# A change to a kernel

A Trainium2 kernel in raw Bass. Each change is traced through the code before it is run; then its result is given, and at the end why.

## The inputs

From the reference program:

~~~python
D_MODEL = 1024
BATCH = 1
SEQ = 1024
DEPTH = 1
MLA_HEADS = 8
MLA_Q_RANK = 384
MLA_KV_RANK = 256
MLA_NOPE = 128
MLA_ROPE = 64
MLA_V = 128
MLA_WIDTH = MLA_HEADS * MLA_V
RET_HEADS = 4
RET_QK = 256
RET_V = 512
RET_WIDTH = RET_HEADS * RET_V
RET_CHUNK = 128
ATTN_BLOCK = 128
ROPE_THETA = 10000.0
EPS = 1e-6
IN_SIZES = (MLA_Q_RANK, MLA_KV_RANK, MLA_ROPE, MLA_WIDTH,
            RET_HEADS * RET_QK, RET_HEADS * RET_QK, RET_WIDTH, RET_WIDTH,
            D_MODEL, D_MODEL)
IN_TOTAL = 384 + 256 + 64 + 1024 + 1024 + 1024 + 2048 + 2048 + 1024 + 1024
kernel_name = "hybrid_mla_retention_gated_block"
_drawn_inputs = setup_inputs
def setup_inputs(seed: int = 0) -> dict:
    key = jax.random.key(seed)
    ks = jax.random.split(key, 17)
    f32 = jnp.float32
    def w(k, shape, fan_in):
        return jax.random.normal(k, shape, f32) * (fan_in ** -0.5)
    def gain(k, shape):
        return 1.0 + 0.02 * jax.random.normal(k, shape, f32)
    x = jax.random.normal(ks[0], (BATCH, SEQ, D_MODEL), f32)
    c = jax.random.normal(ks[1], (BATCH, D_MODEL), f32)
    positions = (jnp.arange(SEQ, dtype=jnp.int32)[None, :]
                 + jax.random.randint(ks[2], (BATCH, 1), 0, 1024, dtype=jnp.int32))
    return {
        "x": x,
        "c": c,
        "positions": positions,
        "w_ada": w(ks[3], (DEPTH, D_MODEL, 3 * D_MODEL), D_MODEL),
        "b_ada": 0.02 * jax.random.normal(ks[4], (DEPTH, 3 * D_MODEL), f32),
        "g_pre": gain(ks[5], (DEPTH, D_MODEL)),
        "w_in": w(ks[6], (DEPTH, D_MODEL, IN_TOTAL), D_MODEL),
        "g_q": gain(ks[7], (DEPTH, MLA_Q_RANK)),
        "w_q_up": w(ks[8], (DEPTH, MLA_Q_RANK, MLA_HEADS * (MLA_NOPE + MLA_ROPE)), MLA_Q_RANK),
        "g_kv": gain(ks[9], (DEPTH, MLA_KV_RANK)),
        "w_kv_up": w(ks[10], (DEPTH, MLA_KV_RANK, MLA_HEADS * (MLA_NOPE + MLA_V)), MLA_KV_RANK),
        "g_ret": gain(ks[11], (DEPTH, RET_WIDTH)),
        "w_proj_mla": w(ks[12], (DEPTH, MLA_WIDTH, D_MODEL), MLA_WIDTH),
        "w_proj_ret": w(ks[13], (DEPTH, RET_WIDTH, D_MODEL), RET_WIDTH),
        "w_out": w(ks[14], (DEPTH, D_MODEL, D_MODEL), D_MODEL),
        "g_final": gain(ks[15], (D_MODEL,)),
    }
def setup_inputs(seed=0):
    import zlib
    import numpy as np
    out = dict(_drawn_inputs(seed))
    spreads = {}
    factors = {'b_ada': 2.751, 'g_pre': 4.631, 'g_q': 8.0, 'g_kv': 8.0, 'g_ret': 8.0, 'g_final': 2.849}
    for name, (base, spread) in spreads.items():
        noise = np.random.default_rng([zlib.crc32(name.encode()), seed]).standard_normal(out[name].shape)
        drawn = base * np.exp(spread * noise) if base else spread * noise
        out[name] = __import__('jax').numpy.asarray(drawn.astype(out[name].dtype))
    for name, factor in factors.items():
        out[name] = (out[name] * factor).astype(out[name].dtype)
    return out
~~~

## The kernel

This version passes the check below. Parts that the changes do not touch are left out, as marked.

~~~python
from contextlib import ExitStack
import numpy as np
import concourse.bass as bass
from concourse import mybir
F32 = mybir.dt.float32
F32R = mybir.dt.float32r
I32 = mybir.dt.int32
ALU = mybir.AluOpType
ACT = mybir.ActivationFunctionType
AX = mybir.AxisListType
P = 128
S = 1024
D = 1024
KD = D // P
NT = S // P
HALF = 512
EPS = 1e-6
Q_RANK, KV_RANK, ROPE = 384, 256, 64
KQ, KKV = Q_RANK // P, KV_RANK // P
H_MLA, NOPE, V_MLA = 8, 128, 128
# ... lines 21 to 31 left out
CC_FREQ_RET, CC_FREQ_MLA, CC_SIGN, CC_HALF_PI, CC_EPS = 0, 1, 2, 3, 4
# ... lines 33 to 44 left out
LAT_TILES = KQ + KKV + 1
# ... lines 46 to 52 stand in the diff
    SEQ += [UPS[n], ("g", n)]
# ... lines 54 to 59 left out
R_FILL = len(SEQ)
FILL_TILES = 16
# ... lines 62 to 79 stand in the diff
        def at(name, offset, shape, dt=F32):
# ... lines 81 to 85 left out
        def z(name, kb, shape, dt=F32):
            return at(name, int(Z + kb * KB), shape, dt)
# ... lines 88 to 111 left out
        self.split_stage = z("split_stage", 76, [P, 3, 2, S], F32R)
# ... lines 113 to 128 stand in the diff
        self.r_hi, self.r_lo = z("state_hi", 24, [P, 2, RET_V], F32R), z("state_lo", 28, [P, 2, RET_V], F32R)
        self.k_tok = z("k_tok", 32, [P, 2, RET_QK], F32R)
        self.inner = z("inner", 34, [P, P])
# ... lines 132 to 140 left out
        self.y_raw, self.y_hi, self.y_lo = [], [], []
        for z_set in range(SETS):
# ... lines 143 to 153 left out
        self.stage = small.sb("stage", [P, 2, HALF])
# ... lines 155 to 162 left out
        self.p = pools.enter_context(nc.psum_tensor("p_banks", [P, 8, HALF], F32))
        self.semaphores(sem)
        self.counts()
    def semaphores(self, sem):
# ... lines 167 to 197 left out
        self.evicted = sem("half_tile_evicted")
# ... lines 199 to 209 left out
        self.split_lo_ready = sem("split_lo_ready")
# ... lines 211 to 213 left out
        self.split_stored = [sem("split_stored_%d" % n) for n in range(3)]
        self.upv_summed = sem("upv_summed")
# ... lines 216 to 244 left out
        self.k_turned = sem("k_turned")
        self.k_hi_ready = sem("k_tok_hi_ready")
        self.k_lo_ready = sem("k_tok_lo_ready")
        self.inner_done = sem("inner_done")
        self.masked = sem("inner_masked")
# ... lines 250 to 257 left out
        self.ret_normed = sem("ret_normed")
# ... lines 259 to 266 stand in the diff
        self.t_loaded = [sem("merge_t_even_loaded"), sem("merge_t_odd_loaded")]
        self.merge_summed = sem("merge_summed")
        self.merge_step = sem("merge_step")
        self.merge_added = sem("merge_added")
# ... lines 271 to 284 left out
    def counts(self):
        self.filled = self.set_filled = 0
# ... lines 287 to 297 stand in the diff
            if kind not in "vrf":
# ... lines 299 to 307 left out
            elif kind in "abx":
                rot += 2
                self.free[r] = (self.rot_made, rot)
                if kind == "b" or kind == "x" and i % 2:
                    self.splits[r] = split
# ... lines 313 to 321 stand in the diff
                    summed += 1
                    self.done[r] = (self.summed, summed)
# ... lines 324 to 330 left out
        self.dense_evicted = evicted
# ... lines 332 to 337 left out
    def weight(self, r):
        a = self.a
        kind, i = SEQ[r]
        if kind == "k":
            return a["w_k_up"][i], KKV * P
# ... lines 343 to 349 stand in the diff
        return a["w_dense"][base[kind] + i], D
    def load_weight(self, sp, r):
        if r >= R_END:
            return
        if r >= RING:
            sp.wait_ge(self.w_lo_ready, r - RING + 1)
        src, width = self.weight(r)
        sp.dma_start(self.w_raw[:, r % RING, 0:width], src).then_inc(self.w_loaded[r % RING], 16)
    def split_weight(self, act, r):
# ... lines 359 to 361 left out
        if r >= RING:
            act.wait_ge(*self.done[r - RING])
# ... lines 364 to 366 left out
    def lower_weight(self, dve, r):
        if r >= R_END:
            return
        dve.wait_ge(self.w_hi_ready, r + 1)
        width = self.weight(r)[1]
        self.nc.vector.tensor_tensor(self.w_lo[:, r % RING, 0:width], self.w_raw[:, r % RING, 0:width],
                                     self.w_hi[:, r % RING, 0:width].bitcast(F32), ALU.subtract)\
# ... lines 374 to 387 stand in the diff
        return n - n // NT
    def sync(self, sp):
# ... lines 390 to 407 left out
        for r in range(R_V):
# ... lines 409 to 414 left out
            if r == LAT_TILES:
                sp.wait_ge(self.evicted, 2 * LAT_TILES)
# ... lines 417 to 419 left out
            if SEQ[r - 2] == ("b", 1):
                sp.wait_ge(self.rot_made, 8)
# ... lines 422 to 428 stand in the diff
                    if k >= 2:
# ... lines 430 to 435 left out
            elif kind == "b":
                for part in range(2):
                    self.store_split(sp, self.splits[r] + part, d["qr_hl"][i, part])
# ... lines 439 to 449 stand in the diff
            g, part = divmod(r - R_V, V_PARTS)
# ... lines 451 to 453 left out
            if r == R_V + 2:
                sp.wait_ge(self.gate_stored, 16)
                for n in range(3):
                    sp.wait_ge(self.split_stored[n], self.store_count[n])
# ... lines 458 to 464 stand in the diff
                    n = g * NT + tile
                    sp.wait_ge(self.v_lo_ready, n + 1)
                    sp.dma_start(d["v_ret"][g, tile], self.v_stage[:, n % 4, :, :].bitcast(F32))\
# ... lines 468 to 473 stand in the diff
    def store_halves(self, sp, dst, evicted):
        for half in range(2):
            sp.wait_ge(self.evicted, evicted - 1 + half)
            sp.dma_start(dst[:, half * HALF:(half + 1) * HALF], self.stage[:, half, :]).then_inc(self.stored[half], 16)
    def store_split(self, sp, s, dst):
        sp.wait_ge(self.split_lo_ready, s + 1)
        sp.dma_start(dst, self.split_stage[:, s % 3, :, :].bitcast(F32)).then_inc(self.split_stored[s % 3], 16)
    def store_turned(self, sp, s, pair):
        h, is_k = divmod(pair, 2)
        dst = self.d["qk"][h].rearrange("m p c -> p m c")
        for part in range(2):
            if is_k:
                sp.wait_ge(self.rot_added, 4 + 2 * pair + part + 1)
                col = (8 + part) * P
# ... lines 488 to 490 left out
            for low in range(2):
                col = (4 * is_k + 2 * low + part) * P
# ... lines 493 to 503 left out
                         d["qr_hl"][h // 4, q % 2][row:row + 32, q // 2, :]).then_inc(self.qk_loaded[s], 16)
# ... lines 505 to 511 stand in the diff
            sp.wait_ge(self.y_done, 4 * (h - 1))
        sp.dma_start(self.head_gate[:, h % 2, :], self.d["act_t"][h]).then_inc(self.head_gate_loaded[h % 2], 16)
    def sync_attention(self, sp):
        d = self.d
        units = 0
# ... lines 517 to 570 left out
    def load_t(self, sp, unit):
        z_set, part = divmod(unit, 2 * KD)
        tile, half = divmod(part, 2)
        if unit >= 2:
            sp.wait_ge(self.merge_added, unit - 1)
        sp.dma_start(self.merge_t[:, unit % 2, :],
                     self.d["act_t"][H_MLA + GATES + (KD if z_set else 0) + tile][:, half * HALF:(half + 1) * HALF])\
            .then_inc(self.t_loaded[unit % 2], 16)
    def sync_retention(self, sp):
        d = self.d
        sp.wait_ge(self.fill_summed, 2 * FILL_TILES)
# ... lines 582 to 604 stand in the diff
            sp.dma_start(d["y_ret"][4 * h:4 * h + 4].rearrange("a p n -> p a n")[:, :, m * P:(m + 1) * P],
# ... lines 606 to 623 stand in the diff
            self.load_weight(sp, R_MERGE + tile + RING + 1)
            for half in range(2):
                unit = 2 * tile + half
                if unit + 2 < 2 * SETS * KD:
                    self.load_t(sp, unit + 2)
            if tile == 2 * KD:
                sp.wait_ge(self.merge_summed, 4 * KD)
# ... lines 631 to 649 left out
        for done in self.out_stored:
            sp.wait_ge(done, 32 * NT // 2)
    def store_out(self, sp, n, half):
        cut = slice(half * HALF, (half + 1) * HALF)
# ... lines 654 to 657 left out
        for pair in range(2 + TURNS // 2):
# ... lines 659 to 662 left out
    def scalar(self, act):
# ... lines 664 to 672 left out
        for half in range(2):
# ... lines 674 to 703 left out
        for r in range(R_V):
# ... lines 705 to 707 left out
            elif kind in "qk":
# ... lines 709 to 718 stand in the diff
                for part in range(2):
                    act.wait_ge(self.rot_added, 2 * pair + part + 1)
# ... lines 721 to 751 left out
        for r in range(R_V, R_FILL):
            g, part = divmod(r - R_V, V_PARTS)
            if part == V_PARTS - 1:
# ... lines 755 to 763 stand in the diff
                                         scale=t["ret_cols"][:, n:n + 1]).then_inc(self.v_hi_ready, 1)
            self.split_weight(act, r + RING)
# ... lines 766 to 768 left out
    def evict(self, act, r, halves):
        act.wait_ge(*self.done[r])
        kind, i = SEQ[r]
        for half in range(2):
# ... lines 773 to 789 left out
    def split_hi(self, act, s, src, heads=False):
        if s < 3:
            act.wait_ge(self.consts_split, 3)
            act.wait_ge(self.roped, 5)
        else:
            act.wait_ge(self.split_stored[s % 3], self.stores_before[s])
        self.nc.scalar.activation(self.split_out(s, 0, heads), src, ACT.Copy).then_inc(self.split_hi_ready, 1)
    def scalar_attention(self, act):
        nc, p = self.nc, self.p
        units = 0
        for g in range(STEPS + 4):
            while units < self.units_after(self.fill_plan, g - 1):
                act.wait_ge(self.fill_summed, units + 1)
                act.wait_ge(self.stored[units % 2], 16 * (H_MLA + GATES + units // 2))
                nc.scalar.activation(self.stage[:, units % 2, :], p[:, 1 + units % 3, :], ACT.Tanh, scale=0.5)\
                    .then_inc(self.evicted, 1)
                if units % 2:
                    self.split_weight(act, R_FILL + units // 2 + RING)
                units += 1
            if g < STEPS:
# ... lines 810 to 815 stand in the diff
                                     p[:, 6:8, :].rearrange("p a n -> p (a n)")[:, 0:width], ACT.Exp,
                                     bias=self.neg_max[:, cell], accum_out=self.row_sum[:, cell]).then_inc(self.exp_done, 1)
            if g >= 4 and g % 2 == 0:
                pair = (g - 4) // 2
                act.wait_ge(self.y_done, pair + 1)
                if pair >= 2:
                    act.wait_ge(self.y_stored[pair % 2], 16 * (pair // 2))
# ... lines 823 to 834 left out
    def scalar_retention(self, act):
# ... lines 836 to 846 left out
        units = 0
        for n in range(CHUNK_STEPS):
# ... lines 849 to 862 left out
            nc.scalar.activation(self.out_n[:, s, :], p[:, 4, :], ACT.Identity, scale=self.ret_rstd[:, cell],
# ... lines 864 to 877 stand in the diff
                                  scale=self.t["cols"][:, COL_GRET + i - KD:COL_GRET + i - KD + 1])\
            .then_inc(self.set_hi_ready, 1)
# ... lines 880 to 882 left out
# ... lines 883 to 896 stand in the diff
                    self.split_out_weight(act, k - 1)
                act.wait_ge(self.merge_added, 2 * tile + 2)
# ... lines 899 to 916 left out
        col = (CC_FREQ_RET, CC_FREQ_MLA)[b]
        done = 7 * (1 - b)
# ... lines 919 to 924 left out
        for i, part in enumerate((TURN_1, TURN_2, TURN_3)):
# ... lines 926 to 928 left out
    def split_low(self, dve, s, src, heads=False):
        dve.wait_ge(self.split_hi_ready, s + 1)
        self.nc.vector.tensor_tensor(self.split_out(s, 1, heads), src, self.split_out(s, 0, heads).bitcast(F32),
                                     ALU.subtract).then_inc(self.split_lo_ready, 1)
    def rot_products(self, dve, r):
        kind, i = SEQ[r]
        first = kind == "a" or kind == "x" and i % 2 == 0
# ... lines 936 to 946 left out
        if kind in "ab":
# ... lines 948 to 950 left out
        for part in range(2):
            self.nc.vector.tensor_tensor(self.rot[:, part + (0 if first else 2), :], self.two_banks(r),
                                         tables[part if first else 1 - part], ALU.mult).then_inc(self.rot_made, 1)
    def vector(self, dve):
        nc, t, latent = self.nc, self.t, self.latent
        cols = t["cols"]
        for half in range(2):
# ... lines 958 to 1022 left out
        for r in range(R_V):
            kind, i = SEQ[r]
            if kind in "qk":
                self.split_low(dve, self.splits[r], self.two_banks(r))
# ... lines 1027 to 1035 stand in the diff
                    self.split_low(dve, self.splits[r] + part, self.rot[:, 3 * part, :])
# ... lines 1037 to 1107 left out
        units = 0
# ... lines 1109 to 1156 left out
    def merge_unit(self, dve, unit):
        nc = self.nc
        z_set, part = divmod(unit, 2 * KD)
        tile, half = divmod(part, 2)
        gate = self.merge_t[:, unit % 2, :]
        out = self.merged[tile][:, half * HALF:(half + 1) * HALF]
        dve.wait_ge(self.merge_summed, unit + 1)
        dve.wait_ge(self.t_loaded[unit % 2], 16 * (unit // 2 + 1))
        src = self.p[:, self.merge_bank(unit), :]
        if z_set == 0:
            nc.vector.scalar_tensor_tensor(out=out, in0=gate, scalar=1.0, in1=src, op0=ALU.add, op1=ALU.mult)\
                .then_inc(self.merge_added, 1)
            return
        nc.vector.scalar_tensor_tensor(out=gate, in0=gate, scalar=1.0, in1=src, op0=ALU.add, op1=ALU.mult)\
            .then_inc(self.merge_step, 1)
        dve.wait_ge(self.merge_step, unit - 2 * KD + 1)
# ... lines 1173 to 1179 stand in the diff
        nc, p, t = self.nc, self.p, self.t
        def next_chunk(n):
# ... lines 1182 to 1188 stand in the diff
            dve.wait_ge(self.i_hi_ready, n + 1)
            nc.vector.tensor_tensor(self.i_lo[:, :], self.inner[:, :], self.i_hi[:, :].bitcast(F32), ALU.subtract)\
                .then_inc(self.i_lo_ready, 1)
        next_chunk(0)
        for half in range(2):
            dve.wait_ge(self.stored[half], 16 * (H_MLA + GATES + FILL_TILES))
            dve.wait_ge(self.y_stored[half], 16 * H_MLA * 2)
        units = 0
        for n in range(CHUNK_STEPS):
# ... lines 1198 to 1204 stand in the diff
                units += 1
# ... lines 1206 to 1213 left out
            col = 2 * CHUNK_STEPS + n
# ... lines 1215 to 1228 left out
            if n >= 2:
# ... lines 1230 to 1235 stand in the diff
        self.nc.vector.scalar_tensor_tensor(out=self.y_lo[i][:, :], in0=self.y_raw[i][:, :],
                                            scalar=self.t["cols"][:, COL_GRET + i - KD:COL_GRET + i - KD + 1],
                                            in1=self.y_hi[i][:, :].bitcast(F32), op0=ALU.mult, op1=ALU.subtract)\
            .then_inc(self.set_lo_ready, 1)
    def lower_out_weight(self, dve, k):
        dve.wait_ge(self.out_hi_ready, k + 1)
        self.nc.vector.tensor_tensor(self.out_lo[k][:, :], self.out_raw[k][:, :], self.out_hi[k][:, :].bitcast(F32),
# ... lines 1243 to 1257 stand in the diff
                    self.lower_out_weight(dve, k - 1)
# ... lines 1259 to 1264 left out
        for n in range(NT):
            s = n % 2
            for half in range(2):
                cut = slice(half * HALF, (half + 1) * HALF)
# ... lines 1269 to 1288 left out
    def tensor(self, pe):
# ... lines 1290 to 1367 left out
        for r in range(FIRST, R_V):
# ... lines 1369 to 1384 left out
            for half in range(2):
                ins = products(r, half, x_hi, x_lo, ks)
            ins.then_inc(self.summed, 1)
            if r in (7, 9):
# ... lines 1389 to 1392 left out
                for half in range(2):
                    last = nc.tensor.matmul(p[:, 6 + half, :], t["ones"][:, :],
                                            self.total[:, b, half * HALF:(half + 1) * HALF], start=True, stop=True)
# ... lines 1396 to 1402 stand in the diff
                last.then_inc(self.gate_summed, 1)
        for r in range(R_V, R_FILL):
            g, part = divmod(r - R_V, V_PARTS)
            pe.wait_ge(self.w_lo_ready, r + 1)
            slot = r % RING
            for i in range(2):
                k = 2 * part + i
                for tile in range(NT):
# ... lines 1411 to 1419 left out
                    cut = slice(i * HALF, (i + 1) * HALF)
# ... lines 1421 to 1432 left out
    def v_up(self, pe, r):
# ... lines 1434 to 1452 stand in the diff
            unit, m = divmod(self.filled, UNIT)
            k, kind = divmod(m, 3)
            r, half = R_FILL + unit // 2, unit % 2
            slot, tok = r % RING, slice(half * HALF, (half + 1) * HALF)
            out = self.p[:, 1 + unit % 3, :]
            if m == 0:
                pe.wait_ge(self.w_lo_ready, r + 1)
                if unit < 3:
                    pe.wait_ge(self.v_lo_ready, V_GROUPS * NT - 2 + unit)
                else:
                    pe.wait_ge(self.evicted, self.dense_evicted + unit - 2)
            w = self.w_lo if kind == 2 else self.w_hi
            x = self.h_lo if kind == 1 else self.h_hi
            ins = nc.tensor.matmul(out, w[:, slot, k * P:(k + 1) * P], x[:, k, tok], start=(m == 0), stop=(m == UNIT - 1))
            if m == UNIT - 1:
                ins.then_inc(self.fill_summed, 1)
            self.filled += 1
    def fill_set(self, pe, upto):
        nc = self.nc
# ... lines 1472 to 1492 stand in the diff
        def scores(g):
# ... lines 1494 to 1533 left out
        for g in range(STEPS + 3):
# ... lines 1535 to 1540 left out
            if 1 <= g <= STEPS:
# ... lines 1542 to 1545 left out
                for c, j, count in self.chunks(b):
# ... lines 1547 to 1551 left out
                    last.then_inc(self.turned, 1)
# ... lines 1553 to 1561 stand in the diff
            pe.wait_ge(self.k_lo_ready, n)
# ... lines 1563 to 1566 left out
    def inner_scores(self, pe, n):
# ... lines 1568 to 1576 stand in the diff
            self.nc.tensor.matmul(out, k_hi, q_lo, start=False, stop=False)
            last = self.nc.tensor.matmul(out, k_lo, q_hi, start=False, stop=(b == 1))
        last.then_inc(self.inner_done, 1)
    def tensor_retention(self, pe):
        nc, p, t = self.nc, self.p, self.t
        def outputs(n):
            m, out = n % NT, p[:, 4, :]
            v, qk = self.v_chunk[n % 3], self.qk[:, n % 3, :, :]
# ... lines 1585 to 1632 left out
    def merge_products(self, unit, k):
        tile, half = divmod(unit, 2)
        y = tile // KD * KD + k
        slot, cut, tok = (R_MERGE + tile) % RING, slice(k * P, (k + 1) * P), slice(half * HALF, (half + 1) * HALF)
# ... lines 1637 to 1640 left out
    def tensor_merge(self, pe):
# ... lines 1642 to 1649 stand in the diff
                last = self.merge_products(unit, k)
                if k == KD - 1:
                    last.then_inc(self.merge_summed, 1)
# ... lines 1653 to 1663 stand in the diff
                pe.wait_ge(self.set_lo_ready, 2 * KD)
            if tile < SETS * KD - 1:
                for half in range(2):
                    for k in range(KD):
                        last = self.merge_products(2 * tile + half, k)
                    last.then_inc(self.merge_summed, 1)
# ... lines 1670 to 1703 left out
def build(nc, a, out):
    with ExitStack() as ctx:
        def sem(name):
            return ctx.enter_context(nc.semaphore(name))
        def scratch(name, shape, dt=F32):
            return nc.dram_tensor(name, shape, dt, kind="Internal").ap()
        d = {
            "act_t": scratch("act_t", (ACT_TILES, P, S)),
            "v_ret": scratch("v_ret", (H_RET, NT, P, 2, RET_V)),
            "ret_tables": scratch("ret_tables", (2, P, S)),
# ... lines 1714 to 1720 stand in the diff
            "y_ret": scratch("y_ret", (H_RET * 4, P, S)),
# ... lines 1722 to 1728 left out
            "causal_kq": arena.sb("causal_kq", [P, P]), "ret_cols": arena.sb("ret_cols", [P, 3 * CHUNK_STEPS]),
# ... lines 1730 to 1766 left out
def kernel(**inputs):
# ... lines 1768 to 1776 left out
    w_kv = inputs["w_kv_up"][0].reshape(KV_RANK, H_MLA, NOPE + V_MLA)
# ... lines 1778 to 1781 left out
    ada_columns = [0, 1, 2, 3, 8, 9, 10, 11, 4, 5, 6, 7, 12, 13, 14, 15]
# ... lines 1783 to 1789 stand in the diff
    arrays = {
# ... lines 1791 to 1819 left out
~~~

## The check

Each version is built for the chip and then run in the instruction-level simulator with its race detector on. The run must end, and the outputs must be finite and agree with the reference within bounds. A version can fail by a data race, a semaphore race, a deadlock, NaN or inf, wrong values, a read of memory that it has not written, or a refusal by the build. The simulator fills memory that was never written with NaN and refuses most reads of bytes that still belong to an earlier tile. The race detector takes semaphore waits and drains, with what follows from them, as order. Queue order serves between TensorE's matmuls and transposes, except in the row-tile case below; on another engine it does not order a compute instruction's write after an earlier compute instruction's read, whatever the distance. It also counts as data races, when nothing orders them, two engines on one PSUM bank and 32-partition quadrant, reads included; two matmuls from different row tiles of one tiling mode into one bank and quadrant; and two Pool instructions in which different Q7 cores both read or both write the same 16 partitions, the cores being counted from each operand's start partition. A wait on an engine's compute instruction covers its earlier compute instructions. Most reads of SBUF or PSUM bytes last written under another tensor's name are refused, padding included.

## Change 1, to the kernel above

~~~diff
--- before.py
+++ after.py
@@ -46,7 +46,7 @@
 K_PE = KQ + KKV
 RING, FIRST = 3, 3
 UPS = [("q", 0), ("q", 1), ("q", 2), ("q", 3), ("a", 0), ("b", 0), ("q", 4), ("q", 5), ("q", 6), ("q", 7), ("a", 1),
-       ("b", 1)] + [("k", h) for h in range(H_MLA)] + [("v", 0), ("v", 1)]
+       ("b", 1)] + [("k", h) for h in range(H_MLA)] + [("v", n) for n in range(4)]
 GATES, TURNS = 16, 16
 SEQ = [("l", n) for n in range(LAT_TILES)] + [("m", n) for n in range(H_MLA)]
 for n in range(GATES):
@@ -62,18 +62,21 @@
 SEQ += [("f", n) for n in range(FILL_TILES)]
 R_MERGE = len(SEQ)
 SETS = 3
+SET1_SPLIT = {29: (0,), 30: (1, 2), 31: (3, 4, 5, 6, 7)}
+SET2_SPLIT = {9: (0, 1), 10: (2, 3), 11: (4,), 12: (5,), 13: (6,), 14: (7,)}
 SEQ += [("p", n) for n in range(SETS * KD)]
 R_END = len(SEQ)
-R_GATE_ROW = SEQ.index(("v", 1)) + 2
+R_LAST_V = SEQ.index(("v", 3))
+R_GATE_ROW = R_LAST_V + 1
 V_BANKS = [6, 7, 4, 5, 0, 1, 2, 3]
-MERGE_BANKS = [(1, 2), (6, 7), (4, 5), (3, 0)]
+MERGE_BANKS = [(6, 7), (4, 5), (0, 2), (1, 3)]
 STEPS = H_MLA * NT
 CHUNKS = [1, 1, 1, 1, 2, 2, 2, 2]
 BEFORE = [sum(CHUNKS[:i]) for i in range(NT + 1)]
-FILL_STEP = [14, 14, 14, 12, 12, 10, 10, 10]
+FILL_STEP = [14, 13, 13, 12, 11, 10, 9, 9]
+FILL_END = [12, 13, 15]
 UNIT = 3 * KD
 CHUNK_STEPS = H_RET * NT
-SET0_FIRST, SET0_LAST = 2, 31
 class Layer:
     def __init__(self, nc, sem, a, t, d, out, pools):
         self.nc, self.a, self.t, self.d, self.out = nc, a, t, d, out
@@ -113,16 +116,16 @@
         self.gate_w = z("ada_gate_w", 16, [P, 2, D])
         self.gate = z("gate_row", 24, [P, D])
         self.b_gate = z("b_gate_row", 28, [P, D])
-        self.v_stage = z("v_stage", 80, [P, 4, 2, HALF], F32R)
+        self.v_stage = z("v_stage", 32, [P, 4, 2, HALF], F32R)
         self.q_rope = z("q_rope", 8, [P, 2, S], F32R)
         self.q = [z("q_even", 56, [P, 2, S], F32R), z("q_odd", 16, [P, 2, S], F32R)]
         self.k = [z("k_even", 64, [P, 2, S], F32R), z("k_odd", 24, [P, 2, S], F32R)]
-        self.prob = z("prob", 32, [P, 2, S])
+        self.prob = z("prob", 88, [P, 2, S])
         self.head_gate = z("head_gate", 40, [P, 2, S])
         self.v = z("v_head", 48, [P, NT, 2, V_MLA], F32R)
         self.pt_hi, self.pt_lo = z("pt_hi", 72, [P, NT, 256], F32R), z("pt_lo", 80, [P, NT, 256], F32R)
-        self.y_full = z("y_full", 88, [P, 2, 256])
-        self.y_pair = z("y_pair", 90, [P, 2, 2, 256], F32R)
+        self.y_full = z("y_full", 38, [P, 2, 256])
+        self.y_pair = z("y_pair", 96, [P, 2, 2, 256], F32R)
         self.qk = z("qk_chunk", 56, [P, 3, 10, P], F32R)
         self.v_chunk = [z("v_chunk_%d" % n, kb, [P, 2, RET_V], F32R) for n, kb in enumerate((8, 40, 12))]
         self.gate_chunk = z("gate_chunk", 16, [P, 3, 4, P])
@@ -259,8 +262,8 @@
         self.out_turned = sem("out_turned")
         self.yr_done = sem("y_ret_done")
         self.yr_stored = [sem("y_ret_even_stored"), sem("y_ret_odd_stored")]
-        self.set_loaded = sem("set_0_loaded")
-        self.set1_loaded = [sem("set_1_tile_loaded_%d" % n) for n in range(KD)]
+        self.set_loaded = [sem("set_0_and_1_tile_loaded_%d" % n) for n in range(KD)]
+        self.set0_free = sem("set_0_free")
         self.set2_loaded = sem("set_2_loaded")
         self.set_hi_ready = sem("set_hi_ready")
         self.set_lo_ready = sem("set_lo_ready")
@@ -287,11 +290,10 @@
         self.fill_plan, self.set_plan = [], []
         done = 0
         for g in range(STEPS + 3):
-            done = min(done + (FILL_STEP[g % NT] if g < STEPS else 0), FILL_TILES * 2 * UNIT)
+            done += FILL_STEP[g % NT] if g < STEPS else FILL_END[g - STEPS]
             self.fill_plan.append(done)
         for n in range(CHUNK_STEPS):
-            part = min(max(n - SET0_FIRST + 1, 0), SET0_LAST - SET0_FIRST)
-            self.set_plan.append(2 * KD * UNIT * part // (SET0_LAST - SET0_FIRST))
+            self.set_plan.append(12 * n + 6 if n < CHUNK_STEPS - 1 else 2 * KD * UNIT)
         self.done, self.free, self.splits, self.store_count = {}, {}, {}, [0, 0, 0]
         summed = evicted = split = rot = 0
         for r, (kind, i) in enumerate(SEQ[:R_MERGE]):
@@ -313,9 +315,9 @@
                     split += 2
             elif kind == "v":
                 self.splits[r] = split
-                split += NT
+                split += 4
                 self.free[r] = (self.split_lo_ready, split)
-                self.done[r] = (self.upv_summed, NT * (i + 1))
+                self.done[r] = (self.upv_summed, 4 * (i + 1))
             elif kind == "r":
                 g, part = divmod(i, V_PARTS)
                 if part < V_PARTS - 1:
@@ -343,7 +345,7 @@
         if kind in "qab":
             return a["w_q_up"][i if kind == "q" else H_MLA + 2 * i + (kind == "b")], KQ * P
         if kind == "v":
-            return a["w_v_up"][i], D
+            return a["w_v_up"][i], KKV * 256
         base = dict(l=0, m=LAT_TILES, g=R_UP, x=R_UP + GATES, r=R_UP + GATES + TURNS)
         base["f"] = base["r"] + V_GROUPS * V_PARTS
         base["p"] = base["f"] + FILL_TILES
@@ -374,14 +376,20 @@
             .then_inc(self.w_lo_ready, 1)
     def two_banks(self, r):
         return self.p[:, 2 * (r % 3):2 * (r % 3) + 2, :].rearrange("p a n -> p (a n)")
-    def v_up_bank(self, r, tile):
-        return (2 * (r % 3), 2 * (r % 3) + 1, 6, 7)[tile % 4]
+    def v_up_bank(self, r, pair):
+        return (2 * (r % 3), 2 * (r % 3) + 1, 6, 7)[pair]
+    def v_up_tile(self, r, pair):
+        return self.p[:, self.v_up_bank(r, pair), :].rearrange("p (h n) -> p h n", n=V_MLA)
     def split_out(self, s, part, heads):
         stage = self.split_stage[:, s % 3, :, :]
-        return stage[:, 0, :].rearrange("p (h l n) -> p h l n", h=4, l=2)[:, :, part, :] if heads else stage[:, part, :]
+        return stage.rearrange("p a n -> p (a n)")[:, 0:2 * HALF].rearrange("p (h l n) -> p h l n", l=2, n=V_MLA)[:, :, part, :] \
+            if heads else stage[:, part, :]
     def chunks(self, g):
         h, i = divmod(g, NT)
         return [(BEFORE[NT] * h + BEFORE[i] + c, 4 * c, min(4, i + 1 - 4 * c)) for c in range(CHUNKS[i])]
+    def set_units(self, step):
+        done = self.units_after(self.set_plan, step)
+        return done if done == 2 * KD else min(done, 2 * KD - 2)
     def units_after(self, plan, step):
         return plan[min(step, len(plan) - 1)] // UNIT if step >= 0 else 0
     def states_before(self, n):
@@ -422,7 +430,7 @@
                 sp.dma_start(self.ret_tables[:, :, :], d["ret_tables"].rearrange("a p n -> p a n"))\
                     .then_inc(self.tables_loaded, 16)
             if r == R_GATE_ROW:
-                sp.wait_ge(*self.free[SEQ.index(("v", 1))])
+                sp.wait_ge(*self.free[R_LAST_V])
                 sp.dma_start(self.b_gate[:, :], a["b_gate"].partition_broadcast(P)).then_inc(self.b_gate_loaded, 16)
             if 0 <= r - R_GATE_ROW - 1 < KD // 2:
                 for k in range(2 * (r - R_GATE_ROW - 1), 2 * (r - R_GATE_ROW)):
@@ -439,11 +447,11 @@
             elif kind == "x" and i % 2:
                 self.store_turned(sp, self.splits[r], i // 2)
             elif kind == "v":
-                for tile in range(NT):
-                    s = self.splits[r] + tile
+                for pair in range(4):
+                    s = self.splits[r] + pair
                     sp.wait_ge(self.split_lo_ready, s + 1)
-                    sp.dma_start(d["v_hl"][4 * i:4 * i + 4].rearrange("h p t n -> p h t n")[:, :, tile, :],
-                                 self.split_stage[:, s % 3, 0, :].bitcast(F32).rearrange("p (h n) -> p h n", h=4))\
+                    sp.dma_start(d["v_hl"][i, :, 2 * pair:2 * pair + 2, :],
+                                 self.split_stage[:, s % 3, 0, :].bitcast(F32).rearrange("p (t n) -> p t n", t=2))\
                         .then_inc(self.split_stored[s % 3], 16)
         for r in range(R_V, R_FILL):
             self.load_weight(sp, r + RING + 1)
@@ -458,7 +466,6 @@
                 sp.wait_ge(self.rot_stored, 16 * 2 * H_RET)
                 for h in range(2):
                     self.load_qk(sp, h)
-                    self.load_head_gate(sp, h)
                 self.load_v(sp, 0)
             if part == V_PARTS - 1:
                 for tile in range(NT):
@@ -468,6 +475,8 @@
                         .then_inc(self.v_stored[n % 4], 16)
         for done in self.v_stored:
             sp.wait_ge(done, 16 * V_GROUPS * NT // 4)
+        for h in range(2):
+            self.load_head_gate(sp, h)
         self.sync_attention(sp)
         self.sync_retention(sp)
         self.sync_output(sp)
@@ -505,7 +514,8 @@
     def load_v(self, sp, h):
         if h:
             sp.wait_ge(self.pv_done, 4 * h)
-        sp.dma_start(self.v[:, :, :, :].rearrange("p t l n -> p t (l n)").bitcast(F32), self.d["v_hl"][h])\
+        sp.dma_start(self.v[:, :, :, :].rearrange("p t l n -> p t (l n)").bitcast(F32),
+                     self.d["v_hl"][h // 2][:, :, h % 2 * 2 * V_MLA:(h % 2 + 1) * 2 * V_MLA])\
             .then_inc(self.v_loaded, 16)
     def load_head_gate(self, sp, h):
         if h >= 2:
@@ -582,23 +592,25 @@
         for half in range(2):
             sp.wait_ge(self.stored[half], 16 * (H_MLA + GATES + FILL_TILES))
             sp.wait_ge(self.y_stored[half], 16 * H_MLA * 2)
-        for k in range(KD):
-            sp.dma_start(self.y_lo[k][:, :].bitcast(F32), d["y_hl"][k][:, 1, :]).then_inc(self.set_loaded, 16)
-            sp.dma_start(self.y_hi[k][:, :].bitcast(F32), d["y_hl"][k][:, 0, :]).then_inc(self.set_loaded, 16)
-        self.load_t(sp, 0)
-        self.load_t(sp, 1)
+        for k in range(5):
+            self.load_set0(sp, k)
         units = 0
         for n in range(CHUNK_STEPS):
+            if n == 1:
+                for k in range(5, KD):
+                    self.load_set0(sp, k)
+                self.load_t(sp, 0)
+                self.load_t(sp, 1)
             if n + 3 < CHUNK_STEPS:
                 self.load_qk_chunk(sp, n + 3)
                 self.load_v_chunk(sp, n + 3)
-            while units < self.units_after(self.set_plan, n - 1):
+            while units < self.set_units(n - 1):
                 if units % 2 == 1:
                     self.load_weight(sp, R_MERGE + units // 2 + RING + 1)
                 self.load_t(sp, units + 2)
                 units += 1
-            if units == 2 * KD and n == SET0_LAST:
-                for k in range(KD):
+            if n == CHUNK_STEPS - 1:
+                for k in (5, 6, 7):
                     self.load_set(sp, 1, k)
             h, m = divmod(n, NT)
             sp.wait_ge(self.yr_done, n + 1)
@@ -606,18 +618,30 @@
                          self.y_ret[:, n % 2, :, :]).then_inc(self.yr_stored[n % 2], 16)
             if n + 3 < CHUNK_STEPS:
                 self.load_gate_chunk(sp, n + 3)
+            for k in {CHUNK_STEPS - 4: (0,), CHUNK_STEPS - 3: (1, 2), CHUNK_STEPS - 2: (3, 4)}.get(n, ()):
+                self.load_set(sp, 1, k)
+    def load_set0(self, sp, k):
+        sp.dma_start(self.y_hi[k][:, :].bitcast(F32), self.d["y_hl"][k][:, 0, :]).then_inc(self.set_loaded[k], 16)
+        sp.dma_start(self.y_lo[k][:, :].bitcast(F32), self.d["y_hl"][k][:, 1, :]).then_inc(self.set_loaded[k], 16)
     def load_set(self, sp, z_set, k):
         i = z_set * KD + k
-        loaded = self.set1_loaded[k] if z_set == 1 else self.set2_loaded
-        if z_set == 1 and k == 0:
-            sp.wait_ge(self.merge_summed, 2 * KD)
-            for done in self.yr_stored:
-                sp.wait_ge(done, 16 * 2 * NT // 2)
+        loaded = self.set_loaded[k] if z_set == 1 else self.set2_loaded
+        if z_set == 1:
+            if k < KD - 1:
+                sp.wait_ge(self.set0_free, k + 1)
+            else:
+                sp.wait_ge(self.merge_summed, 2 * KD)
+            if k == 0:
+                for done in self.yr_stored:
+                    sp.wait_ge(done, 16 * 2 * NT // 2)
         sp.dma_start(self.y_raw[i][:, :], self.d["y_ret"][i - KD]).then_inc(loaded, 16)
     def sync_output(self, sp):
         a, d = self.a, self.d
         for done in self.yr_stored:
             sp.wait_ge(done, 16 * CHUNK_STEPS // 2)
+        self.load_weight(sp, R_MERGE + KD + RING)
+        self.load_t(sp, 2 * KD)
+        self.load_t(sp, 2 * KD + 1)
         for k in range(KD):
             self.load_set(sp, 2, k)
         for tile in range(KD, 3 * KD):
@@ -709,10 +733,9 @@
                 act.wait_ge(*self.done[r])
                 self.split_hi(act, self.splits[r], self.two_banks(r))
             elif kind == "v":
-                for tile in range(NT):
-                    act.wait_ge(self.upv_summed, NT * i + tile + 1)
-                    self.split_hi(act, self.splits[r] + tile,
-                                  self.p[:, self.v_up_bank(r, tile), :].rearrange("p (h n) -> p h n", h=4), True)
+                for pair in range(4):
+                    act.wait_ge(self.upv_summed, 4 * i + pair + 1)
+                    self.split_hi(act, self.splits[r] + pair, self.v_up_tile(r, pair), True)
             self.split_weight(act, r + RING)
             if kind == "b" or kind == "x" and i % 2:
                 pair = i if kind == "b" else 2 + i // 2
@@ -755,9 +778,6 @@
                 for tile in range(NT):
                     n = g * NT + tile
                     act.wait_ge(self.v_summed, n + 1)
-                    if n == 0:
-                        for slot in range(3):
-                            act.wait_ge(self.split_stored[slot], self.store_count[slot])
                     if n >= 4:
                         act.wait_ge(self.v_stored[n % 4], 16 * (n // 4))
                     nc.scalar.activation(self.v_stage[:, n % 4, 0, :], self.p[:, V_BANKS[tile], :], ACT.Copy,
@@ -810,6 +830,9 @@
                 width = (g % NT + 1) * P
                 cell = slice(g % 4, g % 4 + 1)
                 act.wait_ge(self.neg_done, g + 1)
+                if g == 0:
+                    for slot in range(3):
+                        act.wait_ge(self.split_stored[slot], self.store_count[slot])
                 if g >= 2:
                     act.wait_ge(self.turned, self.chunks(g - 2)[-1][0] + 1)
                 nc.scalar.activation(self.prob[:, g % 2, 0:width],
@@ -864,14 +887,16 @@
                                  bias=self.ret_shift[:, cell]).then_inc(self.ret_normed, 1)
             if n + 1 < CHUNK_STEPS:
                 next_chunk(n + 1)
-            while units < self.units_after(self.set_plan, n):
+            for k in SET1_SPLIT.get(n, ()):
+                self.split_set(act, 1, k)
+            while units < self.set_units(n):
                 if units % 2:
                     self.split_weight(act, R_MERGE + units // 2 + RING)
                 units += 1
     def split_set(self, act, z_set, k):
         i = z_set * KD + k
         if z_set == 1:
-            act.wait_ge(self.set1_loaded[k], 16)
+            act.wait_ge(self.set_loaded[k], 48)
         else:
             act.wait_ge(self.set2_loaded, 16 * KD)
         self.nc.scalar.activation(self.y_hi[i][:, :], self.y_raw[i][:, :], ACT.Copy,
@@ -883,14 +908,11 @@
     def scalar_output(self, act):
         nc, p = self.nc, self.p
         consts = self.t["consts"]
-        for k in range(KD):
-            self.split_set(act, 1, k)
         for tile in range(KD, 3 * KD):
             act.wait_ge(self.merge_summed, 2 * tile + 2)
             self.split_weight(act, R_MERGE + tile + RING)
-            if KD < tile < 2 * KD:
-                for k in ((tile - KD - 1,) if tile < 2 * KD - 1 else (KD - 2, KD - 1)):
-                    self.split_set(act, 2, k)
+            for k in SET2_SPLIT.get(tile, ()):
+                self.split_set(act, 2, k)
             if tile >= 2 * KD:
                 k = tile - 2 * KD
                 if 1 <= k <= 4:
@@ -1027,9 +1049,8 @@
             elif kind in "abx":
                 self.rot_products(dve, r)
             elif kind == "v":
-                for tile in range(NT):
-                    self.split_low(dve, self.splits[r] + tile,
-                                   self.p[:, self.v_up_bank(r, tile), :].rearrange("p (h n) -> p h n", h=4), True)
+                for pair in range(4):
+                    self.split_low(dve, self.splits[r] + pair, self.v_up_tile(r, pair), True)
             self.lower_weight(dve, r + RING)
             if kind == "b" or kind == "x" and i % 2:
                 for part in range(2):
@@ -1173,7 +1194,7 @@
         nc.vector.tensor_tensor(out, out, gate, ALU.add).then_inc(self.merge_added, 1)
     def merge_bank(self, unit):
         if unit < 2 * KD:
-            return 1 + unit % 2
+            return 1 + unit % 3
         tile, half = divmod(unit, 2)
         return MERGE_BANKS[tile % 4][half]
     def vector_retention(self, dve):
@@ -1182,7 +1203,7 @@
             dve.wait_ge(self.inner_done, n + 1)
             if n:
                 dve.wait_ge(self.i_lo_ready, n)
-            nc.vector.tensor_tensor(self.inner[:, :], p[:, 3, 0:P], t["causal_kq"][:, :], ALU.mult).then_inc(self.masked, 1)
+            nc.vector.tensor_tensor(self.inner[:, :], p[:, 5, 2 * P:3 * P], t["causal_kq"][:, :], ALU.mult).then_inc(self.masked, 1)
             dve.wait_ge(self.k_hi_ready, n + 1)
             nc.vector.tensor_tensor(self.k_tok[:, 1, :], p[:, 5, 0:RET_QK], self.k_tok[:, 0, :].bitcast(F32),
                                     ALU.subtract).then_inc(self.k_lo_ready, 1)
@@ -1198,7 +1219,7 @@
             h, m = divmod(n, NT)
             s = n % 2
             cell = slice(s, s + 1)
-            while units < self.units_after(self.set_plan, n - 1):
+            while units < self.set_units(n - 1):
                 self.merge_unit(dve, units)
                 if units % 2:
                     self.lower_weight(dve, R_MERGE + units // 2 + RING)
@@ -1230,6 +1251,11 @@
                 dve.wait_ge(self.yr_stored[s], 16 * (n // 2))
             nc.vector.tensor_tensor(self.y_ret[:, s, :, :], p[:, 0, :].rearrange("p (a n) -> p a n", n=P),
                                     self.gate_chunk[:, n % 3, :, :], ALU.mult).then_inc(self.yr_done, 1)
+            for k in SET1_SPLIT.get(n, ()):
+                self.lower_set(dve, 1, k)
+        for unit in range(units, 2 * KD):
+            self.merge_unit(dve, unit)
+        self.lower_weight(dve, R_MERGE + KD - 1 + RING)
     def lower_set(self, dve, z_set, k):
         i = z_set * KD + k
         dve.wait_ge(self.set_hi_ready, i - KD + 1)
@@ -1243,15 +1269,12 @@
                                      ALU.subtract).then_inc(self.out_lo_ready, 1)
     def vector_output(self, dve):
         nc, p = self.nc, self.p
-        for k in range(KD):
-            self.lower_set(dve, 1, k)
         for tile in range(KD, 3 * KD):
             for half in range(2):
                 self.merge_unit(dve, 2 * tile + half)
             self.lower_weight(dve, R_MERGE + tile + RING)
-            if KD < tile < 2 * KD:
-                for k in ((tile - KD - 1,) if tile < 2 * KD - 1 else (KD - 2, KD - 1)):
-                    self.lower_set(dve, 2, k)
+            for k in SET2_SPLIT.get(tile, ()):
+                self.lower_set(dve, 2, k)
             if tile >= 2 * KD:
                 k = tile - 2 * KD
                 if 1 <= k <= 4:
@@ -1396,7 +1419,7 @@
                 last.then_inc(self.lat_summed, 1)
             if r == R_GATE_ROW + 7:
                 pe.wait_ge(self.gate_step, KD)
-                pe.wait_ge(*self.free[SEQ.index(("v", 1))])
+                pe.wait_ge(*self.free[R_LAST_V])
                 for half in range(2):
                     last = nc.tensor.matmul(p[:, 6 + half, :], t["ones"][:, :],
                                             self.gate[:, half * HALF:(half + 1) * HALF], start=True, stop=True)
@@ -1434,19 +1457,19 @@
         nc = self.nc
         i, slot = SEQ[r][1], r % RING
         for tile in range(NT):
-            if tile >= 4:
-                pe.wait_ge(self.split_lo_ready, self.splits[r] + tile - 3)
-            elif i and tile >= 2:
-                pe.wait_ge(self.split_lo_ready, self.splits[SEQ.index(("v", 0))] + 5 + tile)
+            pair, col = tile // 2, tile % 2 * 256
+            if i and tile >= 4 and tile % 2 == 0:
+                pe.wait_ge(self.split_lo_ready, self.splits[SEQ.index(("v", i - 1))] + pair + 1)
             tok = slice(tile * P, (tile + 1) * P)
-            out = self.p[:, self.v_up_bank(r, tile), :]
+            out = self.p[:, self.v_up_bank(r, pair), col:col + 256]
             for k in range(KKV):
-                cut = slice(k * HALF, (k + 1) * HALF)
+                cut = slice(k * 256, (k + 1) * 256)
                 nc.tensor.matmul(out, self.c_hi[:, KQ + k, tok], self.w_hi[:, slot, cut], start=(k == 0), stop=False)
                 nc.tensor.matmul(out, self.c_lo[:, KQ + k, tok], self.w_hi[:, slot, cut], start=False, stop=False)
                 last = nc.tensor.matmul(out, self.c_hi[:, KQ + k, tok], self.w_lo[:, slot, cut],
                                         start=False, stop=(k == KKV - 1))
-            last.then_inc(self.upv_summed, 1)
+            if tile % 2:
+                last.then_inc(self.upv_summed, 1)
     def fill(self, pe, upto):
         nc = self.nc
         while self.filled < upto:
@@ -1472,21 +1495,28 @@
         while self.set_filled < upto:
             unit, m = divmod(self.set_filled, UNIT)
             k, kind = divmod(m, 3)
+            if unit >= 2 * KD - 2:
+                pair, m = divmod(self.set_filled - (2 * KD - 2) * UNIT, 3)
+                k, half = divmod(pair, 2)
+                unit, kind, m = 2 * KD - 2 + half, m, 3 * k + m
             r, half = R_MERGE + unit // 2, unit % 2
             slot, tok = r % RING, slice(half * HALF, (half + 1) * HALF)
             out = self.p[:, self.merge_bank(unit), :]
             if m == 0:
                 pe.wait_ge(self.w_lo_ready, r + 1)
-                if unit < 2:
-                    pe.wait_ge(self.set_loaded, 16 * 2 * KD)
+                if unit < 3:
                     pe.wait_ge(self.evicted, self.dense_evicted + 2 * FILL_TILES)
                 else:
-                    pe.wait_ge(self.merge_added, unit - 1)
+                    pe.wait_ge(self.merge_added, unit - 2)
+            if unit == 0 and kind == 0:
+                pe.wait_ge(self.set_loaded[k], 32)
             w = self.w_lo if kind == 2 else self.w_hi
             x = (self.y_lo if kind == 1 else self.y_hi)[k]
             ins = nc.tensor.matmul(out, w[:, slot, k * P:(k + 1) * P], x[:, tok], start=(m == 0), stop=(m == UNIT - 1))
             if m == UNIT - 1:
                 ins.then_inc(self.merge_summed, 1)
+            elif unit == 2 * KD - 1 and kind == 2:
+                ins.then_inc(self.set0_free, 1)
             self.set_filled += 1
     def tensor_attention(self, pe):
         nc, t, p = self.nc, self.t, self.p
@@ -1553,9 +1583,10 @@
                     self.fill(pe, min(end, self.filled + (end - start) // 4))
             self.fill(pe, end)
             if g == STEPS:
-                self.inner_scores(pe, 0)
+                self.fill(pe, self.fill_plan[g + 1])
                 pe.wait_ge(self.pt_lo_ready, BEFORE[NT] * H_MLA)
                 self.turn_keys(pe, 0)
+                self.inner_scores(pe, 0)
     def turn_keys(self, pe, n):
         pe.wait_ge(self.chunk_loaded[n % 3], 16 * (n // 3 + 1))
         if n:
@@ -1568,9 +1599,7 @@
         pe.wait_ge(self.chunk_loaded[n % 3], 16 * (n // 3 + 1))
         if n:
             pe.wait_ge(self.masked, n)
-        else:
-            pe.wait_ge(self.evicted, self.dense_evicted + 2 * FILL_TILES - 2)
-        out, qk = self.p[:, 3, 0:P], self.qk[:, n % 3, :, :]
+        out, qk = self.p[:, 5, 2 * P:3 * P], self.qk[:, n % 3, :, :]
         for b in range(2):
             q_hi, q_lo, k_hi, k_lo = (qk[:, 2 * part + b, :] for part in range(4))
             self.nc.tensor.matmul(out, k_hi, q_hi, start=(b == 0), stop=False)
@@ -1642,8 +1671,10 @@
         first = [KD, KD + 1]
         for tile in first:
             pe.wait_ge(self.w_lo_ready, R_MERGE + tile + 1)
-        pe.wait_ge(self.merge_added, 2 * KD)
         pe.wait_ge(self.r_lo_ready, 2 * self.states_before(CHUNK_STEPS))
+        pe.wait_ge(self.ret_normed, CHUNK_STEPS)
+        pe.wait_ge(self.k_lo_ready, CHUNK_STEPS)
+        pe.wait_ge(self.masked, CHUNK_STEPS)
         for k in range(KD):
             pe.wait_ge(self.set_lo_ready, k + 1)
             for unit in range(2 * KD, 2 * KD + 4):
@@ -1653,11 +1684,10 @@
         for tile in range(KD + 2, SETS * KD):
             pe.wait_ge(self.w_lo_ready, R_MERGE + tile + 1)
             if tile == KD + 2:
-                pe.wait_ge(self.ret_normed, CHUNK_STEPS)
-                pe.wait_ge(self.k_lo_ready, CHUNK_STEPS)
+                pe.wait_ge(self.yr_done, CHUNK_STEPS)
+                pe.wait_ge(self.merge_added, 2 * KD - 2)
             elif tile == KD + 3:
-                pe.wait_ge(self.masked, CHUNK_STEPS)
-                pe.wait_ge(self.yr_done, CHUNK_STEPS)
+                pe.wait_ge(self.merge_added, 2 * KD)
             else:
                 pe.wait_ge(self.merge_added, 2 * (tile - 4) + 2)
             if tile == 2 * KD:
@@ -1714,7 +1744,7 @@
             "q_hl": scratch("q_hl", (H_MLA, P, 2, S)),
             "k_hl": scratch("k_hl", (H_MLA, P, 2, S)),
             "qr_hl": scratch("qr_hl", (2, 2, P, 2, S)),
-            "v_hl": scratch("v_hl", (H_MLA, P, NT, 2 * V_MLA)),
+            "v_hl": scratch("v_hl", (H_MLA // 2, P, NT, 4 * V_MLA)),
             "qk": scratch("qk_chunks", (H_RET, NT, P, 10 * P)),
             "gate": scratch("gate_rows", (P, D)),
             "y_hl": scratch("y_hl", (H_MLA, P, 2, S)),
@@ -1783,7 +1813,7 @@
     def tiles(w):
         return groups(w, P).reshape(-1, P, w.shape[0])
     w_v = w_in[:, 3776:5824].reshape(V_PARTS, 2, P, V_GROUPS, RET_V).transpose(3, 0, 2, 1, 4).reshape(-1, P, D)
-    w_kv_v = w_kv[:, :, NOPE:].reshape(KKV, P, 2, HALF).transpose(2, 1, 0, 3).reshape(2, P, D)
+    w_kv_v = w_kv[:, :, NOPE:].reshape(KKV, P, 4, 2 * V_MLA).transpose(2, 1, 0, 3).reshape(4, P, 4 * V_MLA)
     q_rope = [w_q[:, 4 * i:4 * i + 4, NOPE + 32 * part:NOPE + 32 * part + 32].reshape(Q_RANK, P)
               for i in range(2) for part in range(2)]
     turned = [w_in[:, col + RET_QK * h:col + RET_QK * h + RET_QK] for h in range(H_RET) for col in (1728, 2752)]
~~~

### Trace

1. The diff in order.
   - UPS: four "v" entries instead of two. SET1_SPLIT, SET2_SPLIT and FILL_END are added, and R_GATE_ROW, MERGE_BANKS and FILL_STEP change.
   - SBUF: v_stage moves to KB 32, prob to 88, y_full to 38, y_pair to 96.
   - Semaphores: set_loaded per tile and set0_free.
   - Plans: fill_plan, set_plan and the new set_units.
   - v up-projection: pairs of token tiles, v_hl as (4, P, 8, 512), w_kv_v as (4, P, 512).
   - SP: head_gate loads later, set 0 loads split up, set 1 loads during steps 28 to 31.
   - ACT: the split_stored wait moves from v_stage to the first exp.
   - Merge units 0 to 15: banks 1 to 3. Inner scores: bank 3 to bank 5, columns 256 to 383.
   - PE: inner_scores(0) now follows turn_keys(0). The tensor_merge waits are rearranged.

2. v up-projection. Tile 0 writes columns 0:256 of a bank and tile 1 writes 256:512, then one upv_summed increment follows, so a layer gives 4. ACT waits 4*i+pair+1, and `self.done` is 4*(i+1). The second group's start clears bits over the whole bank, but the first group is closed by then. Banks 6 and 7 are reused by pairs 2 and 3, where PE waits for split_lo of the previous v. The (h l n) view covers 4*2*128 = 1024 columns. The store regroups it as two tokens of 512 columns, and the load takes 256 for h%2. Counts and layout agree.

3. SBUF moves.
   - split_stage covers 76 to 100. prob covers 88 to 96, and its first write now waits for all split stores.
   - y_pair at 96 to 100 follows later in the attention.
   - v_stage covers 32 to 48, y_full 38 to 40 and head_gate 40 to 48. Head_gate loads now stand after every v_stored wait.
   - Whether an earlier tensor at 32 to 48 is still being stored when v_stage is first written depends on placements left out. That stays open and carries no finding.

4. Fill plan. The sum of FILL_STEP is 91, times 8 is 728, plus 12+13+15 = 768 = 16*2*24. At g=64 PE fills to 753, inside unit 31. Its start needs 29 evictions, which ACT reaches at g=61, since plan[60]=700. ACT runs to g=67, so all 32 units leave. No cycle.

5. Set plan. It is 12n+6, and 384 at n=31. Units 14 and 15 interleave from count 336. With filled=336, pair=0, k=0, unit=14. With 339, half=1, unit=15, m=0. The end of unit 15's k=0 is at 342 = 12*28+6, so set0_free reaches 1 at n=28, where SP loads k=0. k=1,2 need 354 at n=29, and k=3,4 need 366 at n=30. k=7 uses merge_summed 16. Unit 14 starts after merge_added 12 and unit 15 after 13, both from units handled before step 28. set_units is 14 at n=30 and 16 at n=31. No deadlock shows.

6. Rings. In its loop SP loads up to R_MERGE+10, then R_MERGE+11 in sync_output. ACT splits +10 after unit 15, and DVE lowers +10 after its loop. load_t goes to 15, then 16 and 17. Set tile k is loaded with 32 for set 0 and 48 for set 1, and set 1's load comes after set 0's was consumed. Counts close.

7. Merge banks. Units 16 to 19 take banks 6, 7, 4 and 5, after r_lo_ready, ret_normed, k_lo_ready and masked. Tile 10 takes banks 0 and 2 after yr_done and merge_added 14, and unit 13 was on bank 1+13%3=2. Tile 11 takes 1 and 3 after 16, where units 15 and 14 were. These close.

8. Bank 5 in the retention. DVE reads `p[:, 5, 0:RET_QK]` for the low part of the turned keys, so turned keys occupy columns 0:256. Inner scores now go to `self.p[:, 5, 2 * P:3 * P]`, bytes disjoint but the bank and all four quadrants the same. The PSUM page of the Trainium skill says that two different engines at once on one bank and quadrant collide even on disjoint columns, reads with reads included. Columns alone do not separate them.

9. Is PE's inner write ordered against the read of the keys? For n=0 the printed order is `self.turn_keys(pe, 0)` then `self.inner_scores(pe, 0)`. The latter waits only for chunk_loaded; its wait on evictions is gone. For n>0 it waits for masked n, which speaks of the previous chunk. No wait on k_hi_ready n+1 precedes the matmuls. The producer of k_hi_ready reads bank 5: DVE subtracts k_tok[:,0] from those same columns, and the first half is ACT's rounded copy. From chunk 1 on, once the turn is complete ACT may read bank 5 while PE streams six matmuls into it.

10. Does DVE bring an order? Its first read of bank 5 is after `dve.wait_ge(self.inner_done, n + 1)` and, for n>0, i_lo_ready n. Its wait on k_hi_ready n+1 stands after the masking instruction. So DVE's inner read and ACT's key read of the same bank have no edge between them in DVE's printed stream. Formerly the inner scores sat in bank 3, so neither pair met.

11. Only ACT waiting for inner_done or masked of the same chunk before its key copy would close both pairs. ACT's next_chunk lies in lines left out, and the diff does not alter it. Its former need was the turned keys, with masked needed for i_hi. The printed waits of PE and DVE give no protection. The reverse direction closes: turn_keys(n) waits for k_lo_ready n, which follows the masking of chunk n-1 on DVE.

12. Weighing. Counts, plans, layouts and the final merge hold. The unresolved v_stage placement is secondary. The bank 5 sharing is met at retention chunk 0 and on each chunk after it, with PE writing or DVE reading beside ACT's key copy. The forecast is a PSUM bank race, with the unseen ACT waits as the main doubt.

Verdict before the run: it fails with a data race (chance of passing: 30 in 100).

### Result

The version failed with a data race.

~~~text
PsumBankConflict: PSUM bank conflict (core 0): DVE READ(p_banks) and the earlier Activation READ(p_banks) both use PSUM bank 5, partitions 0-31, and nothing orders them: the earlier instruction is Activation instruction #525 and engine DVE is only synchronized with Activation instructions through #524.
Prior Instruction I-3041 : ACT Activation wait:S[k_turned]>=1 out=[dt.float32r@k_tok_112_set:[[512, 128], [1, 256]]] in=[dt.float32@p_banks_set+2560:[[4096, 128], [1, 256]], 0, 1, 0] func=ActivationFunctionType.Copy  update:S[k_tok_hi_ready]++1
Current Instruction I-5075 : DVE TensorTensor wait:S[inner_done]>=1 out=[dt.float32@inner_113_set:[[128, 128], [1, 128]]] in=[dt.float32@p_banks_set+2816:[[4096, 128], [1, 128]], dt.float32@causal_kq_55_set:[[128, 128], [1, 128]]] op=AluOpType.mult  update:S[inner_masked]++1
~~~

## Trying a fix

Steps 8 to 10 found this: at chunk 0, ACT's `k_tok` copy, released by `k_turned` 1, and DVE's masking, released by `inner_done` 1, read bank 5 unordered. With both in bank 5, repair must order every inner/key access of different engines. Scoring before turning avoids making PE wait on ACT.

~~~diff
--- before.py
+++ after.py
@@ -287,5 +287,5 @@
         self.out_stored = [sem("out_even_stored"), sem("out_odd_stored")]
     def counts(self):
-        self.filled = self.set_filled = 0
+        self.filled = self.set_filled = self.scored = 0
         self.fill_plan, self.set_plan = [], []
         done = 0
@@ -1204,6 +1204,6 @@
             if n:
                 dve.wait_ge(self.i_lo_ready, n)
+            dve.wait_ge(self.k_hi_ready, n + 1)
             nc.vector.tensor_tensor(self.inner[:, :], p[:, 5, 2 * P:3 * P], t["causal_kq"][:, :], ALU.mult).then_inc(self.masked, 1)
-            dve.wait_ge(self.k_hi_ready, n + 1)
             nc.vector.tensor_tensor(self.k_tok[:, 1, :], p[:, 5, 0:RET_QK], self.k_tok[:, 0, :].bitcast(F32),
                                     ALU.subtract).then_inc(self.k_lo_ready, 1)
@@ -1587,6 +1587,6 @@
                 pe.wait_ge(self.pt_lo_ready, BEFORE[NT] * H_MLA)
                 self.turn_keys(pe, 0)
-                self.inner_scores(pe, 0)
     def turn_keys(self, pe, n):
+        self.inner_scores(pe, n)
         pe.wait_ge(self.chunk_loaded[n % 3], 16 * (n // 3 + 1))
         if n:
@@ -1597,7 +1597,11 @@
         last.then_inc(self.k_turned, 1)
     def inner_scores(self, pe, n):
+        if n < self.scored:
+            return
+        self.scored = n + 1
         pe.wait_ge(self.chunk_loaded[n % 3], 16 * (n // 3 + 1))
         if n:
             pe.wait_ge(self.masked, n)
+            pe.wait_ge(self.k_lo_ready, n)
         out, qk = self.p[:, 5, 2 * P:3 * P], self.qk[:, n % 3, :, :]
         for b in range(2):
~~~

Each chunk's scores are issued before its turn, so `k_turned` covers both writes. ACT reads next, and DVE reads only after `k_hi_ready`. The next scores wait for `k_lo_ready`. The guard issues each chunk once, whichever helper the left-out loop calls first. The main doubts are a wait in that loop that fits the old order badly, and a later race at the moved buffers or in the merge, where the first message hid everything behind it. Chance of passing: 70 in 100.

The patched version passed the check.

The pass bears out the order: scores, turn, ACT's copy, DVE's mask; it was not run on a chip. The patch cures the fault and keeps bank 5. DVE's mask gives up its overlap with ACT's copy. That `k_turned` "covers both writes" rests on `last.then_inc(self.k_turned, 1)`, printed in the patch, and on a wait covering PE's earlier instructions; the turn's own instructions are left out. No run tested the guard or the `k_lo_ready` wait alone.

## Why change 1 failed

The rule is in the stated check and in the Trainium skill's PSUM page: two engines on one bank and quadrant collide, reads included, whatever the columns. Before the change the inner scores had bank 3 and the turned keys bank 5, so neither the scores nor their masking met ACT's key copy.

A chip would be exposed too: the PSUM page measures read-read and write-read collisions with error 1004 and mostly wrong reader data. Not run on a chip.

The trace in hindsight. The forecast was right. Steps 8 to 10 decided it, and step 10 names the very pair in the message. Step 11 is false in "Only ACT waiting for inner_done or masked of the same chunk before its key copy would close both pairs": with inner_done ACT would follow PE's matmuls, yet DVE's mask read starts on that same semaphore, so the two reads would stay unordered; masked would close both. "Only" is false too: the patched version orders both with scores before the turn and DVE's wait on k_hi_ready before the mask. ACT's waits were left out; the message settles the doubt for chunk 0. Step 12's "on each chunk after it" rests on left-out lines: PE's order for the score writes beside the copy, and ACT's waits for the mask beside it. The v_stage doubt of step 3 is not settled by the failure, but the patched version passed with v_stage where the change put it, so the check found no fault there.

To carry over. When a PSUM result moves into free columns of a bank already in use, list every engine that reads or writes that bank in the same 32-partition quadrants and look for an order by waits, direct or through a third engine, between each pair of accesses on different engines, two reads included; disjoint columns give no protection.
